# A change to a kernel

A Trainium2 kernel in raw Bass. Each change is traced through the code before it is run; then its result is given, and at the end why.

## The inputs

From the reference program:

~~~python
D_MODEL = 1024
BATCH = 1
SEQ = 256
DEPTH = 2
CHUNK = 64
Q_BLOCK = 128
EPS = 1e-6
N_EVEN = (DEPTH + 1) // 2
N_ODD = DEPTH // 2
A_HEADS = 8
A_NOPE = 64
A_ROPE = 32
A_V = 64
A_Q_LORA = 256
A_KV_LORA = 128
A_THETA = 10000.0
B_HEADS = 8
B_DH = 64
B_LEFT_CHUNKS = 8
B_BAND = B_LEFT_CHUNKS + 1
B_REL_CLIP = 128
EVEN_IN = A_Q_LORA + A_KV_LORA + A_ROPE + 3 * B_HEADS * B_DH
EVEN_MIX = A_HEADS * A_V + B_HEADS * B_DH
C_HEADS = 8
C_DH = 64
C_ROPE = C_DH // 4
ROPE_THETA = 500000.0
C_MIX = C_HEADS * 2 * C_DH
FF_DENSE = 2752
N_EXPERTS = 8
TOP_K = 2
FF_EXPERT = 3584
kernel_name = 'hybrid_mla_band_diffattn_moe_trunk'
_drawn_inputs = setup_inputs
def setup_inputs(seed: int = 0) -> dict:
    key = jax.random.key(seed)
    ks = iter(jax.random.split(key, 40))
    nrm = lambda shape, scale: jax.random.normal(next(ks), shape, jnp.float32) * scale
    gain = lambda shape: 1.0 + nrm(shape, 0.1)
    d = D_MODEL
    x = nrm((BATCH, SEQ, d), 1.0)
    positions = (jax.random.randint(next(ks), (BATCH, 1), 0, 8192, dtype=jnp.int32)
                 + jnp.arange(SEQ, dtype=jnp.int32)[None, :])
    return {
        'x': x,
        'positions': positions,
        'ev_norm_mix': gain((N_EVEN, d)),
        'ev_w_in': nrm((N_EVEN, d, EVEN_IN), d ** -0.5),
        'ev_g_cq': gain((N_EVEN, A_Q_LORA)),
        'ev_g_ckv': gain((N_EVEN, A_KV_LORA)),
        'ev_w_uq': nrm((N_EVEN, A_Q_LORA, A_HEADS, A_NOPE + A_ROPE), A_Q_LORA ** -0.5),
        'ev_w_ukv': nrm((N_EVEN, A_KV_LORA, A_HEADS, A_NOPE + A_V), A_KV_LORA ** -0.5),
        'ev_a_qnorm': gain((N_EVEN, A_NOPE + A_ROPE)),
        'ev_a_knorm': gain((N_EVEN, A_NOPE + A_ROPE)),
        'ev_b_qnorm': gain((N_EVEN, B_DH)),
        'ev_b_knorm': gain((N_EVEN, B_DH)),
        'ev_b_rel_bias': nrm((N_EVEN, B_HEADS, 2 * B_REL_CLIP + 1), 0.5),
        'ev_w_out': nrm((N_EVEN, EVEN_MIX, d), EVEN_MIX ** -0.5),
        'ev_norm_ff': gain((N_EVEN, d)),
        'ev_ff_gate': nrm((N_EVEN, d, FF_DENSE), d ** -0.5),
        'ev_ff_up': nrm((N_EVEN, d, FF_DENSE), d ** -0.5),
        'ev_ff_down': nrm((N_EVEN, FF_DENSE, d), FF_DENSE ** -0.5),
        'od_norm_mix': gain((N_ODD, d)),
        'od_w_qkv': nrm((N_ODD, d, 3 * C_MIX), d ** -0.5),
        'od_c_qnorm': gain((N_ODD, C_DH)),
        'od_c_knorm': gain((N_ODD, C_DH)),
        'od_lam_q1': nrm((N_ODD, C_DH), 0.1),
        'od_lam_k1': nrm((N_ODD, C_DH), 0.1),
        'od_lam_q2': nrm((N_ODD, C_DH), 0.1),
        'od_lam_k2': nrm((N_ODD, C_DH), 0.1),
        'od_c_subnorm': gain((N_ODD, 2 * C_DH)),
        'od_w_out': nrm((N_ODD, C_MIX, d), C_MIX ** -0.5),
        'od_norm_ff': gain((N_ODD, d)),
        'od_router': nrm((N_ODD, d, N_EXPERTS), d ** -0.5),
        'od_ex_gate': nrm((N_ODD, N_EXPERTS, d, FF_EXPERT), d ** -0.5),
        'od_ex_up': nrm((N_ODD, N_EXPERTS, d, FF_EXPERT), d ** -0.5),
        'od_ex_down': nrm((N_ODD, N_EXPERTS, FF_EXPERT, d), FF_EXPERT ** -0.5),
    }
def setup_inputs(seed=0):
    import zlib
    import numpy as np
    out = dict(_drawn_inputs(seed))
    spreads = {}
    factors = {'od_lam_k1': 8.0, 'od_lam_k2': 6.587}
    for name, (base, spread) in spreads.items():
        noise = np.random.default_rng([zlib.crc32(name.encode()), seed]).standard_normal(out[name].shape)
        drawn = base * np.exp(spread * noise) if base else spread * noise
        out[name] = __import__('jax').numpy.asarray(drawn.astype(out[name].dtype))
    for name, factor in factors.items():
        out[name] = (out[name] * factor).astype(out[name].dtype)
    return out
~~~

## The kernel

This version passes the check below. Parts that the changes do not touch are left out, as marked.

~~~python
import math
from contextlib import ExitStack
import numpy as np
import concourse.bass as bass
from concourse import mybir
F32 = mybir.dt.float32
F32R = mybir.dt.float32r
I32 = mybir.dt.int32
ALU = mybir.AluOpType
ACT = mybir.ActivationFunctionType
AX = mybir.AxisListType
P = 128
D = 1024
T = 256
# ... lines 15 to 22 left out
EVEN_IN = A_QL + A_KVL + A_ROPE + 3 * B_HEADS * B_DH
# ... lines 24 to 28 left out
C_HEADS, C_DH, C_ROPE = 8, 64, 16
C_MIX = C_HEADS * 2 * C_DH
C_GROUPS = 2 * C_HEADS
FF = 2752
E = 8
FE = 3584
N = 512
RAW = 7
SPLIT = 3
# ... lines 38 to 40 left out
ECH = FE // N
# ... lines 42 to 61 left out
def weight_stream():
# ... lines 63 to 66 left out
    for j in range(FCH + 1):
        if j < FCH:
            s += [("gate", j, 0), ("gate", j, 1), ("up", j, 0), ("up", j, 1)]
        if j >= 1:
            s += [("down", j - 1, u) for u in range(-(-min(4, FK - 4 * (j - 1)) // 2))]
    s += [("qkv", j, u) for j in range(3 * C_MIX // N) for u in range(2)]
    s += [("out1", 0, u) for u in range(DC // 2)]
    return s
def expert_stream():
    s = []
    for j in range(ECH + 1):
        if j < ECH:
            s += [("gate", j, 0), ("gate", j, 1), ("up", j, 0), ("up", j, 1)]
        if j >= 1:
            s += [("down", j - 1, 0), ("down", j - 1, 1)]
    return s
STREAM = weight_stream()
DENSE = len(STREAM)
EXPERT = expert_stream()
# ... lines 86 to 91 stand in the diff
    return n % NARROW if n < WIDE_FROM else (n - WIDE_FROM) % RAW
def before(n):
    found = [m for m in range(max(0, n - RAW - NARROW), n) if raw_of(m) == raw_of(n)]
    return found[-1] if found else None
def pieces(n):
    kind, j, u = STREAM[n]
    if kind in ("in", "gate", "up", "qkv"):
        total = {"in": EVEN_IN, "gate": FF, "up": FF, "qkv": 3 * C_MIX}[kind]
        return [(P, 0, 4 * min(N, total - j * N))]
# ... lines 101 to 105 left out
    if kind == "down" and (k + 2) * P > FF:
# ... lines 107 to 111 left out
def trunk(nc, w, out):
    with ExitStack() as ctx:
# ... lines 114 to 124 left out
        hT_hi = sb("hT_hi", [P, 4, T], F32R)
        hT_lo = sb("hT_lo", [P, 4, T], F32R)
# ... lines 127 to 198 left out
        u1 = carve(work, 0, TT, 3 * C_MIX)
        qtc, ktc = carve(work, 6144, C_HEADS, T), carve(work, 8192, C_HEADS, T)
        sqc = carve(work, 6144, TT, 2 * C_MIX)
        S1 = 8
        s1 = carve(work, 10240, S1, 384)
        sqo = u1[:, :, 0:C_MIX]
        pt1 = carve(work, C_MIX, 2, 384)
# ... lines 206 to 214 left out
        ps = ctx.enter_context(nc.psum_tensor("ps", [P, 8, N], F32))
# ... lines 216 to 231 left out
        unit_used = sem("unit_used")
# ... lines 233 to 256 left out
        proj_vec = [sem("proj_vec0"), sem("proj_vec1")]
# ... lines 258 to 312 left out
        hT_part = sem("hT_part")
        hT_ready = sem("hT_ready")
        y_act = sem("y_act")
        y_vec = sem("y_vec")
        scatter_psum = sem("scatter_psum")
        scatter_read = sem("scatter_read")
        stored = sem("stored")
        SCORE_BANKS = (0, 1, 6, 7)
# ... lines 321 to 326 stand in the diff
            return SCORE_BANKS[unit % len(SCORE_BANKS)]
        def output_bank(layer, n):
            per, width = (2, 2 * C_DH) if layer else (4, A_V)
            return 4 + n // per % 2, [t * per * width + n % per * width for t in range(TT)]
        n_gains = 17
        n_rows = 9
        IN_J = -(-EVEN_IN // N)
        QKV_J = 3 * C_MIX // N
        def cols(j, total):
            return j * N, min(N, total - j * N)
        def blocks(bank, n=4):
            return ps[:, bank, 0:n * P].rearrange("p (a b) -> p a b", b=P)
# ... lines 339 to 344 left out
        def _(sp):
# ... lines 346 to 362 left out
            def rows(n):
                kind, j, u = STREAM[n]
                if kind in ("in", "gate", "up", "qkv"):
                    src, total = {"in": (w_in, EVEN_IN), "gate": (ff_gate, FF), "up": (ff_up, FF),
                                  "qkv": (w_qkv, 3 * C_MIX)}[kind]
                    a, m = cols(j, total)
# ... lines 369 to 373 left out
                if kind in ("out0", "out1"):
# ... lines 375 to 390 left out
            def load_expert(i, e):
                for q, (kind, j, u) in enumerate(EXPERT):
                    sp.wait_ge(lo_ready, i * len(EXPERT) + DENSE + q - RAW + 1)
                    one = bass.ds(e, 1)
                    if kind == "down":
                        src = ex_down[one, :, 4 * j + 2 * u:4 * j + 2 * u + 2, :]
                    else:
                        src = (ex_gate if kind == "gate" else ex_up)[one, :, 4 * u:4 * u + 4, j * N:(j + 1) * N]
                    r = raw_of(DENSE + q)
                    dst = raw[:, r, :].rearrange("p (k n) -> p k n", k=2 if kind == "down" else 4)
# ... lines 401 to 433 left out
        def _(act):
# ... lines 435 to 450 left out
            def split_to(end):
                for n in range(done[0], min(end, DENSE)):
                    act.wait_ge(landed[raw_of(n)], 16 * landings(n))
                    if n >= SPLIT:
                        act.wait_ge(unit_used, n - SPLIT + 1)
                    for r, a, m in pieces(n):
                        ins = act.activation(w_hi[0:r, n % SPLIT, a:a + m], raw[0:r, raw_of(n), a:a + m], ACT.Copy)
                    ins.then_inc(hi_ready, 1)
                done[0] = max(done[0], end)
            def parts(c, dst, n=N):
                act.wait_ge(scaled_ready, c + 1)
                act.activation(dst, scaled[:, c % 2, 0:n].rearrange("p (a b) -> p a b", b=P), ACT.Copy).then_inc(parts_hi, 1)
# ... lines 463 to 482 left out
            def project(kind, layer, u, total, chunks):
                for j in chunks:
                    a, m = cols(j, total)
                    n = AT[kind, j, 1]
                    split_to(n + SPLIT + 1 if kind != "in" else min(n + SPLIT + 1, AT["out0", 0, 0]))
                    act.wait_ge(unit_used, n + 1)
                    act.activation(u[:, 0, a:a + m], ps[:, 4 + 2 * (j % 2), 0:m], ACT.Copy).then_inc(proj_act[layer], 1)
            def turn_q(f, dst, rows, col):
                act.wait_ge(qk_psum, f + 1)
                act.activation(dst, blocks(f % 4)[0:rows], ACT.Copy, scale=gcol[0:rows, col:col + 1]).then_inc(q_turned, 1)
# ... lines 493 to 498 left out
            def turn_p(head, pt):
# ... lines 500 to 502 left out
                act.activation(pt[:, head % 2, :], ps[:, 2 + head % 2, 0:384], ACT.Copy).then_inc(p_turned, 1)
            def turn_y(layer, half):
                for t in range(TT):
                    f = 2 * half + t
                    act.wait_ge(yT_psum, 4 * layer + f + 1)
                    scale = 1.0 if layer == 0 else gcol[:, G_SUB:G_SUB + 1]
                    act.activation(xT_hi[:, 4 * half:4 * half + 4, t * P:(t + 1) * P], blocks(f), ACT.Copy,
                                   scale=scale).then_inc(yT_hi, 1)
            norm_roots(0)
            split_to(1)
            norm_parts(0, 0)
            split_to(SPLIT)
            load_rows()
            act.wait_ge(rows_landed, 16 * n_rows)
            act.activation(router_hi[:, :, :], router[:, :, :], ACT.Copy).then_inc(router_split, 1)
            act.wait_ge(angles_ready, 1)
            act.activation(trig[:, :, :, :], turns[:, :, :, :], ACT.Sin).then_inc(trig_ready, 1)
            project("in", 0, u0, EVEN_IN, [0])
            act.wait_ge(proj_vec[0], 1)
# ... lines 522 to 527 left out
            for t in range(TT):
                parts(4 + t, cT(hT_hi, t), 3 * P)
            project("in", 0, u0, EVEN_IN, range(1, UP_AFTER))
            act.wait_ge(unit_used, AT["uq", 0, 0] + 1)
            for t in range(TT):
                for m, (a, n) in enumerate(((0, 512), (512, 256))):
                    act.activation(qa[:, t, a:a + n], ps[:, 2 * t + m, 0:n], ACT.Copy).then_inc(up_act, 1)
            split_to(AT["ukv", 0, 0] + SPLIT + 1)
# ... lines 536 to 540 left out
            split_to(AT["in", UP_AFTER, 0] + SPLIT + 1)
# ... lines 542 to 544 left out
            project("in", 0, u0, EVEN_IN, [UP_AFTER])
            act.wait_ge(proj_vec[0], UP_AFTER + 1)
# ... lines 547 to 550 left out
            project("in", 0, u0, EVEN_IN, range(UP_AFTER + 1, IN_J))
# ... lines 552 to 558 left out
            out0 = AT["out0", 0, 0]
            for i in range(A_HEADS + B_HEADS + TURN_LAG):
                if i in (4, 7, 10):
                    split_to(out0 + i // 3)
# ... lines 563 to 568 left out
            split_to(WIDE_FROM + SPLIT - 1)
            norm_roots(1)
            norm_parts(1, 6)
            split_to(WIDE_FROM + SPLIT)
            for j in range(FCH + 1):
                for t in range(TT):
                    if j < FCH:
                        split_to(AT["gate", j, t] + SPLIT + 1)
                    if j >= 1:
                        m = cols(j - 1, FF)[1]
                        whole, s = m // P, TT * (j - 1) + t
                        act.wait_ge(ff_turned, s + 1)
                        if m % P:
                            act.activation(hT_hi[0:m % P, whole, t * P:(t + 1) * P], ps[0:m % P, 3, whole * P:(whole + 1) * P], ACT.Copy)
                        act.activation(hT_hi[:, 0:whole, t * P:(t + 1) * P], blocks(3, whole), ACT.Copy).then_inc(ff_hT_hi, 1)
                if j < FCH:
                    m = cols(j, FF)[1]
                    act.wait_ge(unit_used, AT["gate", j, 1] + 1)
# ... lines 587 to 590 left out
                    split_to(AT["up", j, 1] + SPLIT + 1)
            last_down = AT["qkv", 0, 0] - 1
            split_to(last_down + SPLIT)
            norm_roots(2)
            split_to(last_down + SPLIT + 1)
            norm_parts(2, 10)
            for m in range(2):
                project("qkv", 1, u1, 3 * C_MIX, range(2 * m, 2 * m + 2))
                act.wait_ge(proj_vec[1], 2 * m + 2)
                act.wait_ge(proj_act[1], 2 * m + 2)
                act.activation(sqc[:, :, m * C_MIX:(m + 1) * C_MIX], u1[:, :, m * C_MIX:(m + 1) * C_MIX],
# ... lines 602 to 604 left out
            project("qkv", 1, u1, 3 * C_MIX, range(4, QKV_J))
# ... lines 606 to 627 left out
            split_to(DENSE)
            def split_unit(i, q):
                r = raw_of(DENSE + q)
                act.wait_ge(landed[r], i * (16 * len(EXPERT) // RAW) + 16 * (DENSE_LANDINGS[r] + q // RAW + 1))
                act.wait_ge(unit_used, i * len(EXPERT) + DENSE + q - SPLIT + 1)
                act.activation(w_hi[:, (DENSE + q) % SPLIT, :], raw[:, r, :], ACT.Copy).then_inc(hi_ready, 1)
            def gathered(i):
                for half in range(2):
                    act.wait_ge(scaled_ready, 2 * i + 18 + half + 1)
                    act.activation(xT_hi[:, 4 * half:4 * half + 4, 0:P], scaled[:, half, :].rearrange("p (a b) -> p a b", b=P),
                                   ACT.Copy).then_inc(parts_hi, 1)
            def outputs(i):
                act.wait_ge(unit_used, i * len(EXPERT) + DENSE)
                act.activation(ysb[:, 0:N], ps[:, 6, :], ACT.Copy).then_inc(y_act, 1)
            def expert(i, first_item=False):
                first = i * len(EXPERT) + DENSE
                if not first_item:
                    for q in range(SPLIT):
                        split_unit(i, q)
                    outputs(i)
                for q, (kind, j, u) in enumerate(EXPERT):
                    if q + SPLIT < len(EXPERT):
                        split_unit(i, q + SPLIT)
                    if kind == "gate" and u == 1:
                        if j >= 2:
                            act.wait_ge(prod_done, i * ECH + j - 1)
                        act.wait_ge(unit_used, first + q + 1)
                        act.activation(sil[:, j % 2, :], ps[:, 2 * (j % 2), :], ACT.Silu).then_inc(silu_done, 1)
                    if q == LAST_UP:
# ... lines 657 to 666 stand in the diff
            norm_parts(3, 14)
            split_unit(0, 2)
            act.wait_ge(gate_diff, 1)
            act.activation(gate_s[:, 5, :], gate_s[:, 4, :], ACT.Exp).then_inc(gate_exp, 1)
            gathered(0)
# ... lines 672 to 681 left out
        def _(dve):
# ... lines 683 to 688 left out
            def split_to(end):
                for n in range(done[0], min(end, DENSE)):
                    dve.wait_ge(hi_ready, n + 1)
                    for r, a, m in pieces(n):
                        ins = dve.tensor_tensor(w_lo[0:r, n % SPLIT, a:a + m], raw[0:r, raw_of(n), a:a + m],
                                                w_hi[0:r, n % SPLIT, a:a + m].bitcast(F32), ALU.subtract)
                    ins.then_inc(lo_ready, 1)
                done[0] = max(done[0], end)
            def scale(c, bank, n, first):
                dve.tensor_tensor(scaled[:, c % 2, 0:n * P].rearrange("p (a b) -> p a b", b=P), blocks(bank, n),
                                  gains(first, n, P), ALU.mult).then_inc(scaled_ready, 1)
            def low_part(c, lo, hi, n=4):
                dve.wait_ge(scaled_ready, c + 1)
                dve.wait_ge(parts_hi, c + 1)
                return dve.tensor_tensor(lo, scaled[:, c % 2, 0:n * P].rearrange("p (a b) -> p a b", b=P),
                                         hi.bitcast(F32), ALU.subtract)
            def norm_apply(k, first, c):
                for t in range(TT):
                    col = slice(2 * k + t, 2 * k + t + 1)
                    dve.wait_ge(root_ready, 2 * k + t + 1)
# ... lines 709 to 714 stand in the diff
                        dve.wait_ge(xT_psum, 4 * k + f + 1)
                        if f >= 2:
                            dve.wait_ge(xT_ready, 4 * k + f - 1)
                        scale(c + f, f, 4, first + 4 * (f % 2))
                    if f >= 1:
                        t, half = divmod(f - 1, 2)
                        v = (slice(None), slice(4 * half, 4 * half + 4), slice(t * P, (t + 1) * P))
                        low_part(c + f - 1, xT_lo[v], xT_hi[v]).then_inc(xT_ready, 1)
            def turn_gains():
                dve.wait_ge(gains_turned, 1)
                dve.tensor_copy(gcol[:, :], ps[:, 7, 0:G_ROWS]).then_inc(gains_ready, 1)
                dve.wait_ge(gains_ready, 1)
                dve.tensor_scalar(gcol[:, G_SUB:G_SUB + 1], gcol[:, G_SUB:G_SUB + 1], 1.0 - LAM_INIT, None,
# ... lines 728 to 738 stand in the diff
                dve.tensor_tensor(tmp[2], x2, cos, ALU.mult)
                link(dve.tensor_tensor(tmp[3], x1, sin, ALU.mult))
                dve.tensor_tensor(x1, tmp[0], tmp[1], ALU.subtract)
                link(dve.tensor_tensor(x2, tmp[2], tmp[3], ALU.add))
            def turn_k(f, dst, rows, col):
                dve.wait_ge(qk_psum, f + 1)
                dve.tensor_scalar(dst, blocks(f % 4)[0:rows], gcol[0:rows, col:col + 1], None, ALU.mult).then_inc(k_turned, 1)
# ... lines 746 to 756 left out
            def low_y(layer, half):
                for t in range(TT):
                    f = 2 * half + t
                    v = (slice(None), slice(4 * half, 4 * half + 4), slice(t * P, (t + 1) * P))
                    dve.wait_ge(yT_hi, 4 * layer + f + 1)
                    if layer == 0:
                        ins = dve.tensor_tensor(xT_lo[v], blocks(f), xT_hi[v].bitcast(F32), ALU.subtract)
                    else:
                        ins = dve.scalar_tensor_tensor(out=xT_lo[v], in0=blocks(f), scalar=gcol[:, G_SUB:G_SUB + 1],
                                                       in1=xT_hi[v].bitcast(F32), op0=ALU.mult, op1=ALU.subtract)
                    ins.then_inc(yT_ready, 1)
            def add_out(banks, last):
                dve.wait_ge(unit_used, last + 1)
                for n in range(4):
                    t, nn = divmod(n, 2)
                    dve.tensor_tensor(h[:, t, nn * N:(nn + 1) * N], h[:, t, nn * N:(nn + 1) * N],
# ... lines 773 to 801 left out
            split_to(SPLIT)
# ... lines 803 to 814 left out
            project("in", 0, u0, EVEN_IN, [0])
# ... lines 816 to 830 left out
            for t in range(TT):
                low_part(4 + t, cT(hT_lo, t), cT(hT_hi, t), 3).then_inc(c_ready, 1)
            project("in", 0, u0, EVEN_IN, range(1, UP_AFTER))
            dve.wait_ge(unit_used, AT["ukv", 0, 0] + 1)
# ... lines 835 to 837 left out
            split_to(AT["ukv", 0, 0] + SPLIT + 1)
# ... lines 839 to 842 left out
            split_to(AT["in", UP_AFTER, 0] + SPLIT + 1)
# ... lines 844 to 856 left out
            project("in", 0, u0, EVEN_IN, [UP_AFTER])
# ... lines 858 to 879 left out
            project("in", 0, u0, EVEN_IN, range(UP_AFTER + 1, IN_J))
            for t in range(TT):
                turn_k(8 + 2 * t + 1, ktb[:, :, t * P:(t + 1) * P], P, G_BK)
            def head_outputs(layer, g):
                per, width, step = (2, 2 * C_DH, 2) if layer else (4, A_V, 1)
                first = g * per
                dve.wait_ge(pv_done, 16 * layer + first + per)
                if not layer:
# ... lines 888 to 890 left out
                bank = output_bank(layer, first)[0]
# ... lines 892 to 894 left out
            out0 = AT["out0", 0, 0]
            for u in range(A_HEADS + B_HEADS):
                if u in (6, 9, 12):
                    split_to(out0 + u // 3 - 1)
# ... lines 899 to 910 left out
            split_to(WIDE_FROM + 2)
            add_out([4, 5, 6, 7], AT["out0", 0, DC // 2 - 1])
            norm_apply(1, G_FF0, 6)
            split_to(WIDE_FROM + SPLIT)
            for j in range(FCH + 1):
                for t in range(TT):
                    if j < FCH:
                        split_to(AT["gate", j, t] + SPLIT + 1)
                    if j >= 1:
                        m = cols(j - 1, FF)[1]
                        whole, s = m // P, TT * (j - 1) + t
                        dve.wait_ge(ff_hT_hi, s + 1)
                        if m % P:
                            v = (slice(0, m % P), whole, slice(t * P, (t + 1) * P))
                            dve.tensor_tensor(hT_lo[v], ps[0:m % P, 3, whole * P:(whole + 1) * P], hT_hi[v].bitcast(F32), ALU.subtract)
                        v = (slice(None), slice(0, whole), slice(t * P, (t + 1) * P))
                        dve.tensor_tensor(hT_lo[v], blocks(3, whole), hT_hi[v].bitcast(F32), ALU.subtract).then_inc(ff_hT, 1)
                if j < FCH:
                    m = cols(j, FF)[1]
                    split_to(AT["up", j, 0] + SPLIT + 1)
                    dve.wait_ge(unit_used, AT["up", j, 1] + 1)
# ... lines 932 to 934 left out
                    split_to(AT["up", j, 1] + SPLIT + 1)
            last_down = AT["qkv", 0, 0] - 1
            split_to(last_down + SPLIT)
            add_out([4, 5, 6, 7], last_down)
            norm_apply(2, G_MIX1, 10)
            split_to(last_down + SPLIT + 1)
# ... lines 941 to 944 left out
            for m in range(2):
                project("qkv", 1, u1, 3 * C_MIX, range(2 * m + (m > 0), 2 * m + 2))
                part = u1[:, :, m * C_MIX:(m + 1) * C_MIX].rearrange("p t (g d) -> p t g d", d=C_DH)
                dve.wait_ge(u_squared, 2 + m + 1)
                dve.tensor_reduce(part_groups(ss, m), sqc[:, :, m * C_MIX:(m + 1) * C_MIX].rearrange("p t (g d) -> p t g d", d=C_DH),
                                  AX.X, ALU.add).then_inc(u_sums, 1)
                project("qkv", 1, u1, 3 * C_MIX, [2 * m + 2])
# ... lines 952 to 955 left out
                    ins = dve.tensor_tensor(part[:, t], part[:, t], r.unsqueeze(2).to_broadcast([P, C_GROUPS, C_DH]), ALU.mult)
                link(ins)
                for t in range(TT):
                    rot = part[:, t, :, 0:C_ROPE]
                    ins = dve.tensor_tensor(rot, rot, gc_rot[:, m:m + 1, :].to_broadcast([P, C_GROUPS, C_ROPE]), ALU.mult)
# ... lines 961 to 967 stand in the diff
            def difference(i):
                dve.wait_ge(exp_done, 16 + 2 * i + 2)
                link(dve.reciprocal(rinv[:, 2 * i:2 * i + 2, :], psum_l[:, 2 * i:2 * i + 2, :]))
                link(dve.scalar_tensor_tensor(out=coef[:, i, :], in0=psum_l[:, 2 * i, :], scalar=lams[:, 5:6],
                                              in1=rinv[:, 2 * i + 1, :], op0=ALU.mult, op1=ALU.mult))
                a, b = (2 * i) % S1, (2 * i + 1) % S1
                for t, (c0, c1) in enumerate(((0, P), (P, 384))):
                    ins = dve.scalar_tensor_tensor(out=s1[:, a, c0:c1], in0=s1[:, b, c0:c1], scalar=coef[:, i, t:t + 1],
                                                   in1=s1[:, a, c0:c1], op0=ALU.mult, op1=ALU.add)
                ins.then_inc(diff_done, 1)
            for i in range(C_HEADS + DIFF_LAG):
                if i < C_HEADS:
# ... lines 980 to 985 stand in the diff
                    head_outputs(1, (i - 7) // 2)
            def output_norm(half):
                heads = xs[:, :, half * N:(half + 1) * N].rearrange("p t (g d) -> p t g d", d=2 * C_DH)
                squares = sqo[:, :, half * N:(half + 1) * N].rearrange("p t (g d) -> p t g d", d=2 * C_DH)
                dve.wait_ge(o_squared, half + 1)
# ... lines 991 to 1001 left out
            split_to(DENSE)
            add_out([4, 5, 6, 7], AT["out1", 0, DC // 2 - 1])
            def split_unit(i, q):
                dve.wait_ge(hi_ready, i * len(EXPERT) + DENSE + q + 1)
                k = (DENSE + q) % SPLIT
# ... lines 1007 to 1013 stand in the diff
            g, gs = gate_t, gate_s
            def per_token(a):
                return a.unsqueeze(2).to_broadcast([P, TT, E])
            link(dve.tensor_scalar(load8[:, 8, :], slots_f[:, 0:E], -1.0, float(E), ALU.mult, ALU.add))
            keys = load8[:, 8:9, :].to_broadcast([P, TT, E])
# ... lines 1019 to 1080 left out
            def gathered(i):
                for half in range(2):
                    dve.wait_ge(gather_psum, 2 * i + half + 1)
                    dve.tensor_tensor(scaled[:, half, :].rearrange("p (a b) -> p a b", b=P), blocks(2 + half),
                                      gains(G_FF1 + 4 * half, 4, P), ALU.mult).then_inc(scaled_ready, 1)
                for half in range(2):
                    v = (slice(None), slice(4 * half, 4 * half + 4), slice(0, P))
# ... lines 1088 to 1090 left out
            def outputs(i):
                dve.wait_ge(unit_used, i * len(EXPERT) + DENSE)
                dve.tensor_copy(ysb[:, N:D], ps[:, 7, :]).then_inc(y_vec, 1)
            def add_scattered(i, n):
                t, nn = divmod(n, 2)
                dve.wait_ge(scatter_psum, 4 * (i - 1) + n + 1)
                dve.tensor_tensor(h[:, t, nn * N:(nn + 1) * N], h[:, t, nn * N:(nn + 1) * N], ps[:, 2 + n, :],
                                  ALU.add).then_inc(scatter_read, 1)
            def expert(i, first_item=False):
                first = i * len(EXPERT) + DENSE
                if not first_item:
                    for q in range(SPLIT):
                        split_unit(i, q)
                    outputs(i)
                for q, (kind, j, u) in enumerate(EXPERT):
                    if q + SPLIT < len(EXPERT):
                        split_unit(i, q + SPLIT)
                    if not first_item:
                        if 1 <= q <= 4:
                            add_scattered(i, q - 1)
                        if q == 6:
                            dve.wait_ge(scatter_read, 4 * i)
# ... lines 1113 to 1122 stand in the diff
                        dve.wait_ge(unit_used, first + q + 1)
                        dve.tensor_tensor(prod[:, j % 2, :], sil[:, j % 2, :], ps[:, 2 * (j % 2) + 1, :], ALU.mult).then_inc(prod_done, 1)
                    if q == LAST_UP:
                        gathered(i + 1)
            select(0, False).then_inc(sel_ready, 1)
# ... lines 1128 to 1133 stand in the diff
            n_over = dve.value_load(over_i[0:1, SPARE:SPARE + 1], min_val=0, max_val=SPARE)
            for s in range(SPARE):
                with dve.If(n_over > s):
                    expert(E + s)
            outputs(n_over + E)
# ... lines 1139 to 1141 left out
        def _(pe):
            def split(n):
                pe.wait_ge(lo_ready, n + 1)
                k = {"uq": 2, "ukv": 1, "out0": 2, "out1": 2, "down": 2}.get(STREAM[n][0], 4)
                m = pieces(n)[0][2] if len(pieces(n)) == 1 else 2 * D
                return [x[:, n % SPLIT, 0:m].rearrange("p (k n) -> p k n", k=k) for x in (w_hi, w_lo)]
            def product(out, x_hi, x_lo, hi, lo, start, stop):
                pe.matmul(out, x_hi, hi, start=start, stop=False)
                pe.matmul(out, x_hi, lo, start=False, stop=False)
                return pe.matmul(out, x_lo, hi, start=False, stop=stop)
# ... lines 1152 to 1158 left out
            def project(layer, kind, total, k, chunks):
                for j in chunks:
                    m = cols(j, total)[1]
                    for u in range(2):
                        hi, lo = split(AT[kind, j, u])
                        for t in range(TT):
                            if j == 0:
                                pe.wait_ge(xT_ready, 4 * k + 2 * t + u + 1)
                            if u == 0 and layer == 0 and j >= UP_AFTER:
                                pe.wait_ge(up_vec, 2 * (j - UP_AFTER) + t + 1)
                            elif u == 0 and j >= 2:
                                pe.wait_ge((proj_act if t == 0 else proj_vec)[layer], j - 1)
                            tok = slice(t * P, (t + 1) * P)
                            for c in range(4):
                                k8 = 4 * u + c
                                ins = product(ps[:, 4 + (2 * j + t) % 4, 0:m], xT_hi[:, k8, tok], xT_lo[:, k8, tok],
                                              hi[:, c, :], lo[:, c, :], k8 == 0, k8 == DC - 1)
                        ins.then_inc(unit_used, 1)
                        if layer == 0 and (j, u) == (1, 0):
                            turn_compressed()
# ... lines 1179 to 1203 left out
            def weigh_values(layer, n, pt, v, width):
                head = 16 * layer + n
                bank, at = output_bank(layer, n)
                per = 2 if layer else 4
                pe.wait_ge(p_turned, head + 1)
                if n % per == 0 and n >= 2 * per:
                    pe.wait_ge(outputs_ready, 4 * layer + n // per - 1)
                p = pt[:, head % 2, :]
                out0, out1 = (ps[:, bank, a:a + width] for a in at)
                pe.matmul(out0, p[:, 0:P], v(0), start=True, stop=True)
                pe.matmul(out1, p[:, P:2 * P], v(0), start=True, stop=False)
                pe.matmul(out1, p[:, 2 * P:384], v(1), start=False, stop=True).then_inc(pv_done, 1)
            def out_projection(layer):
                def turn(half):
                    if layer:
                        pe.wait_ge(y_ready, half + 1)
                    else:
                        pe.wait_ge(outputs_ready, 2 * half + 2)
                    for t in range(TT):
                        for n in range(4):
                            c = 4 * half + n
                            ins = pe.transpose(ps[:, 2 * half + t, n * P:(n + 1) * P], xs[:, t, c * P:(c + 1) * P], ident[:, :])
                        ins.then_inc(yT_psum, 1)
                turn(0)
                pe.wait_ge(outputs_ready, 4 * layer + 4)
                for u in range(DC // 2):
                    if u == 1:
                        turn(1)
                    pe.wait_ge(yT_ready, 4 * layer + 2 * (u // 2) + 2)
                    hi, lo = split(AT[f"out{layer}", 0, u])
                    for c in range(2):
                        k = 2 * u + c
                        for n in range(4):
                            t, nn = divmod(n, 2)
                            tok, col = slice(t * P, (t + 1) * P), slice(nn * N, (nn + 1) * N)
                            ins = product(ps[:, 4 + n, :], xT_hi[:, k, tok], xT_lo[:, k, tok], hi[:, c, col], lo[:, c, col],
                                          k == 0, k == DC - 1)
                    ins.then_inc(unit_used, 1)
# ... lines 1242 to 1245 left out
            project(0, "in", EVEN_IN, 0, range(UP_AFTER))
            pe.wait_ge(c_ready, TT)
            hi, lo = split(AT["uq", 0, 0])
            for t in range(TT):
                for m, (a, n) in enumerate(((0, 512), (512, 256))):
                    for c in range(2):
                        ins = product(ps[:, 2 * t + m, 0:n], cT(hT_hi, t)[:, c, :], cT(hT_lo, t)[:, c, :],
                                      hi[:, c, a:a + n], lo[:, c, a:a + n], c == 0, c == 1)
            ins.then_inc(unit_used, 1)
            hi, lo = split(AT["ukv", 0, 0])
            for t in range(TT):
                pe.wait_ge(proj_act[0], t + 1)
                pe.wait_ge(proj_vec[0], t + 1)
                for m in range(2):
                    ins = product(ps[:, 4 + 2 * t + m, :], cT(hT_hi, t)[:, 2, :], cT(hT_lo, t)[:, 2, :],
                                  hi[:, 0, m * N:(m + 1) * N], lo[:, 0, m * N:(m + 1) * N], True, True)
            ins.then_inc(unit_used, 1)
            project(0, "in", EVEN_IN, 0, range(UP_AFTER, IN_J))
# ... lines 1264 to 1276 left out
            for i in range(heads + VALUE_LAG):
                if i < A_HEADS:
                    scores(i, lambda t: qta[0:A_QK, i, t * P:(t + 1) * P], lambda n: kta[0:A_QK, i, 0:n])
                elif i < heads:
                    pair, m = divmod(i - A_HEADS, 2)
                    r = slice(m * B_DH, (m + 1) * B_DH)
# ... lines 1283 to 1295 left out
            for j in range(FCH + 1):
                for part, kind in enumerate(("gate", "up")):
                    for u in range(2):
                        if j < FCH:
                            m = cols(j, FF)[1]
                            hi, lo = split(AT[kind, j, u])
                            for t in range(TT):
# ... lines 1303 to 1306 left out
                                if j == 0 and kind == "gate":
                                    pe.wait_ge(xT_ready, 4 + 2 * t + u + 1)
                                tok = slice(t * P, (t + 1) * P)
                                for c in range(4):
                                    k = 4 * u + c
                                    ins = product(ps[:, use % 3, 0:m], xT_hi[:, k, tok], xT_lo[:, k, tok], hi[:, c, :], lo[:, c, :],
                                                  k == 0, k == DC - 1)
                            ins.then_inc(unit_used, 1)
                        if kind == "gate" and j >= 1:
                            m, s = cols(j - 1, FF)[1], TT * (j - 1) + u
# ... lines 1317 to 1323 left out
                if j >= 1:
                    pe.wait_ge(ff_hT, TT * j)
                    for k in range(4 * (j - 1), min(4 * j, FK)):
                        if k % 2 == 0:
                            hi, lo = split(AT["down", j - 1, k % 4 // 2])
                        r = min(P, FF - k * P)
                        for n in range(4):
                            t, nn = divmod(n, 2)
                            tok, col = slice(t * P, (t + 1) * P), slice(nn * N, (nn + 1) * N)
                            ins = product(ps[:, 4 + n, :], hT_hi[0:r, k % 4, tok], hT_lo[0:r, k % 4, tok],
                                          hi[0:r, k % 2, col], lo[0:r, k % 2, col], k == 0, k == FK - 1)
                        if k % 2 == 1:
                            ins.then_inc(unit_used, 1)
            norm_turn(2)
            project(1, "qkv", 3 * C_MIX, 2, range(QKV_J))
            pe.wait_ge(qk_normed, 3)
            for t in range(TT):
                for half in range(2):
# ... lines 1342 to 1347 stand in the diff
                if i < C_HEADS:
                    for m in range(2):
                        r = slice(m * C_DH, (m + 1) * C_DH)
                        scores(16 + 2 * i + m, lambda t: qtc[r, i, t * P:(t + 1) * P], lambda n: ktc[r, i, 0:n])
                if TURN_LAG <= i < C_HEADS + TURN_LAG:
                    n = i - TURN_LAG
                    turn_p(16 + n, diff_done, n + 1, s1, 2 * n % S1)
                if i >= VALUE_LAG:
                    n = i - VALUE_LAG
                    weigh_values(1, n, pt1, lambda t: u1[:, t, 2 * C_MIX + n * P:2 * C_MIX + (n + 1) * P], 2 * C_DH)
# ... lines 1358 to 1361 left out
            for c in range(DC):
                ins = product(ps[0:E, 4, 0:T], router_hi[:, c, :], router_lo[:, c, :], xT_hi[:, c, :], xT_lo[:, c, :],
# ... lines 1364 to 1383 left out
            def scatter(i):
# ... lines 1385 to 1387 left out
                for n in range(4):
                    t, nn = divmod(n, 2)
                    pe.matmul(ps[:, 2 + n, :], wselT[:, t, :], ysb[:, nn * N:(nn + 1) * N], start=True, stop=True).then_inc(scatter_psum, 1)
            def expert(i, first_item=False):
                first = i * len(EXPERT) + DENSE
                def turn(j):
                    pe.wait_ge(prod_done, i * ECH + j + 1)
                    if j >= 2:
                        pe.wait_ge(hT_ready, i * ECH + j - 1)
                    elif not first_item:
                        pe.wait_ge(scatter_read, 4 * (i - 1) + 2 + j + 1)
                    if j == ECH - 1:
                        pe.wait_ge(wselT_ready, i + 1)
                    for n in range(4):
                        ins = pe.transpose(ps[:, 4 + j % 2, n * P:(n + 1) * P], prod[:, j % 2, n * P:(n + 1) * P], ident[:, :])
                    ins.then_inc(turn_done, 1)
# ... lines 1404 to 1411 stand in the diff
                    hi, lo = w_hi[:, k, :], w_lo[:, k, :]
                    if kind == "down":
# ... lines 1414 to 1420 stand in the diff
                        if j >= 2 and u == 0:
                            pe.wait_ge(prod_done if kind == "up" else silu_done, i * ECH + j - 1)
                        if j == 1 and u == 0 and not first_item:
                            pe.wait_ge(scatter_read, 4 * (i - 1) + (kind == "up") + 1)
                        for c in range(4):
                            col = slice(c * N, (c + 1) * N)
                            ins = product(ps[:, bank, :], xT_hi[:, 4 * u + c, 0:P], xT_lo[:, 4 * u + c, 0:P], hi[:, col], lo[:, col],
                                          u == 0 and c == 0, u == 1 and c == 3)
                    ins.then_inc(unit_used, 1)
                    if q == 1 and not first_item:
# ... lines 1431 to 1436 stand in the diff
                            ins = pe.transpose(ps[:, 4, t * P:(t + 1) * P], wsel[:, t, :], ident[:, :])
                        ins.then_inc(wselT_psum, 1)
                        gather(i + 1)
            pe.wait_ge(sel_ready, 1)
            gather(0)
# ... lines 1442 to 1479 left out
~~~

## The check

Each version is built for the chip and then run in the instruction-level simulator with its race detector on. The run must end, and the outputs must be finite and agree with the reference within bounds. A version can fail by a data race, a semaphore race, a deadlock, NaN or inf, wrong values, a read of memory that it has not written, or a refusal by the build. The simulator fills memory that was never written with NaN and refuses most reads of bytes that still belong to an earlier tile. The race detector takes semaphore waits and drains, with what follows from them, as order. Queue order serves between TensorE's matmuls and transposes, except in the row-tile case below; on another engine it does not order a compute instruction's write after an earlier compute instruction's read, whatever the distance. It also counts as data races, when nothing orders them, two engines on one PSUM bank and 32-partition quadrant, reads included; two matmuls from different row tiles of one tiling mode into one bank and quadrant; and two Pool instructions in which different Q7 cores both read or both write the same 16 partitions, the cores being counted from each operand's start partition. A wait on an engine's compute instruction covers its earlier compute instructions. Most reads of SBUF or PSUM bytes last written under another tensor's name are refused, padding included.

## Change 1, to the kernel above

~~~diff
--- before.py
+++ after.py
@@ -86,6 +86,7 @@
 AT = {item: n for n, item in enumerate(STREAM)}
 NARROW = 4
 WIDE_FROM = AT["gate", 0, 0]
+LAST_TURN = EXPERT.index(("down", ECH - 2, 0))
 LAST_UP = EXPERT.index(("up", ECH - 1, 1))
 assert len(EXPERT) % RAW == 0 and len(EXPERT) % SPLIT == 0
 def raw_of(n):
@@ -321,6 +322,8 @@
         DIFF_LAG, TURN_LAG, VALUE_LAG = 2, 3, 5
         def part_groups(x, m):
             return x[:, 0:TT * 2 * C_GROUPS].rearrange("p (t g) -> p t g", t=TT)[:, :, m * C_GROUPS:(m + 1) * C_GROUPS]
+        def side(j):
+            return slice(j % 2 * P, (j % 2 + 1) * P)
         def half_heads(x, half):
             return x[:, 0:TT * C_HEADS].rearrange("p (t g) -> p t g", t=TT)[:, :, half * C_HEADS // 2:(half + 1) * C_HEADS // 2]
         def score_bank(unit):
@@ -657,10 +660,10 @@
                         act.wait_ge(wselT_psum, i + 1)
                         act.activation(wselT, blocks(4, 2), ACT.Copy).then_inc(wselT_ready, 1)
                         gathered(i + 1)
-                    if (kind == "gate" and u == 1 and j >= 1) or (kind == "down" and u == 0 and j == ECH - 1):
-                        m = j - 1 if kind == "gate" else j
+                    if (kind == "gate" and u == 1 and j >= 1) or q == LAST_TURN:
+                        m = j - 1 if kind == "gate" else j + 1
                         act.wait_ge(turn_done, i * ECH + m + 1)
-                        act.activation(hT_hi[:, :, 0:P], blocks(4 + m % 2), ACT.Copy).then_inc(hT_part, 1)
+                        act.activation(hT_hi[:, :, side(m)], blocks(4 + m % 2), ACT.Copy).then_inc(hT_part, 1)
             split_unit(0, 0)
             norm_roots(3)
             split_unit(0, 1)
@@ -709,6 +712,7 @@
                     link(dve.reciprocal(rstd[:, col], root[:, col]))
                     dve.tensor_scalar(xs[:, t, :], h[:, t, :], rstd[:, col], None, ALU.mult).then_inc(xs_ready, 1)
                 if k == 0:
+                    split_to(1)
                     turn_gains()
                 for f in range(5):
                     if f < 4:
@@ -728,11 +732,13 @@
                                   ALU.mult).then_inc(gains_ready, 1)
             def project(kind, layer, u, total, chunks):
                 for j in chunks:
-                    a, m = cols(j, total)
                     n = AT[kind, j, 1]
                     split_to(n + SPLIT + 1 if kind != "in" else min(n + SPLIT + 1, AT["out0", 0, 0]))
-                    dve.wait_ge(unit_used, n + 1)
-                    dve.tensor_copy(u[:, 1, a:a + m], ps[:, 5 + 2 * (j % 2), 0:m]).then_inc(proj_vec[layer], 1)
+                    copy_out(kind, layer, u, total, j)
+            def copy_out(kind, layer, u, total, j):
+                a, m = cols(j, total)
+                dve.wait_ge(unit_used, AT[kind, j, 1] + 1)
+                dve.tensor_copy(u[:, 1, a:a + m], ps[:, 5 + 2 * (j % 2), 0:m]).then_inc(proj_vec[layer], 1)
             def rotate(x1, x2, cos, sin, tmp):
                 dve.tensor_tensor(tmp[0], x1, cos, ALU.mult)
                 dve.tensor_tensor(tmp[1], x2, sin, ALU.mult)
@@ -961,7 +967,7 @@
                 link(ins)
                 rotate(part[:, :, :, 0:NF_C], part[:, :, :, NF_C:C_ROPE], cos, sin, rot_c)
             dve.engine_nop().then_inc(qk_normed, 1)
-            project("qkv", 1, u1, 3 * C_MIX, range(5, QKV_J))
+            copy_out("qkv", 1, u1, 3 * C_MIX, QKV_J - 1)
             for t in range(TT):
                 for half in range(2):
                     turn_k(12 + 4 * t + 2 * half + 1, ktc[:, 4 * half:4 * half + 4, t * P:(t + 1) * P], P, G_CK)
@@ -980,6 +986,8 @@
                     for m in range(2):
                         scores(2 * i + m, 16 + 2 * i + m, s1, (2 * i + m) % S1, C_DH ** -0.5, [(0, 384, mask[:, :])],
                                16 + i - S1 // 2 if i >= S1 // 2 else None)
+                if i in (2, 4, 6):
+                    split_to(AT["out1", 0, 0] + i // 2)
                 if i >= DIFF_LAG:
                     difference(i - DIFF_LAG)
                 if i in (7, 9):
@@ -1007,7 +1015,7 @@
                 dve.tensor_tensor(w_lo[:, k, :], raw[:, raw_of(DENSE + q), :], w_hi[:, k, :].bitcast(F32),
                                   ALU.subtract).then_inc(lo_ready, 1)
             norm_apply(3, G_FF1, 14)
-            for q in range(SPLIT):
+            for q in range(SPLIT - 1):
                 split_unit(0, q)
             dve.memset(rank[:, :, ITEMS:ITEMS + 1], FAR)
             dve.memset(comb[:, :, ITEMS:ITEMS + 1], 0.0)
@@ -1113,10 +1121,10 @@
                     if kind == "up" and u == 1 and j == ECH // 2:
                         select(i, True)
                         select(i + 1, False).then_inc(sel_ready, 1)
-                    if (kind == "gate" and u == 1 and j >= 1) or (kind == "down" and u == 0 and j == ECH - 1):
-                        m = j - 1 if kind == "gate" else j
+                    if (kind == "gate" and u == 1 and j >= 1) or q == LAST_TURN:
+                        m = j - 1 if kind == "gate" else j + 1
                         dve.wait_ge(hT_part, i * ECH + m + 1)
-                        dve.tensor_tensor(hT_lo[:, :, 0:P], blocks(4 + m % 2), hT_hi[:, :, 0:P].bitcast(F32),
+                        dve.tensor_tensor(hT_lo[:, :, side(m)], blocks(4 + m % 2), hT_hi[:, :, side(m)].bitcast(F32),
                                           ALU.subtract).then_inc(hT_ready, 1)
                     if kind == "up" and u == 1:
                         dve.wait_ge(silu_done, i * ECH + j + 1)
@@ -1128,6 +1136,7 @@
             spare_items()
             dve.wait_ge(routed, 1)
             gathered(0)
+            split_unit(0, SPLIT - 1)
             expert(0, True)
             with dve.Fori(1, E) as i:
                 expert(i)
@@ -1342,6 +1351,7 @@
                     for m in range(2):
                         turn_heads(12 + 4 * t + 2 * half + m,
                                    lambda n: u1[:, t, m * C_MIX + (4 * half + n) * P:m * C_MIX + (4 * half + n + 1) * P], P)
+            pe.wait_ge(proj_vec[1], QKV_J)
             pe.wait_ge(q_turned, 10)
             pe.wait_ge(k_turned, 10)
             for i in range(C_HEADS + VALUE_LAG):
@@ -1404,8 +1414,6 @@
                 pe.wait_ge(xg_ready, 2 * i + 2)
                 for q, (kind, j, u) in enumerate(EXPERT):
                     if kind == "down" and u == 0:
-                        if j == ECH - 1:
-                            turn(j)
                         pe.wait_ge(hT_ready, i * ECH + j + 1)
                     pe.wait_ge(lo_ready, first + q + 1)
                     k = (DENSE + q) % SPLIT
@@ -1414,7 +1422,7 @@
                         for c in range(2):
                             for nn in range(2):
                                 col = slice(c * D + nn * N, c * D + (nn + 1) * N)
-                                ins = product(ps[:, 6 + nn, :], hT_hi[:, 2 * u + c, 0:P], hT_lo[:, 2 * u + c, 0:P], hi[:, col], lo[:, col],
+                                ins = product(ps[:, 6 + nn, :], hT_hi[:, 2 * u + c, side(j)], hT_lo[:, 2 * u + c, side(j)], hi[:, col], lo[:, col],
                                               j == 0 and u == 0 and c == 0, j == ECH - 1 and u == 1 and c == 1)
                     else:
                         bank = 2 * (j % 2) + (kind == "up")
@@ -1431,6 +1439,8 @@
                         scatter(i)
                     if kind == "gate" and u == 1 and j >= 1:
                         turn(j - 1)
+                    if q == LAST_TURN:
+                        turn(ECH - 1)
                     if q == LAST_UP:
                         pe.wait_ge(sel_ready, i + 2)
                         for t in range(TT):
~~~

### Trace

1. Hunks, in order.
 - `LAST_TURN`: a new constant, the position of `("down", ECH - 2, 0)` in `EXPERT`.
 - `side(j)`: a column slice, 0:128 for even j and 128:256 for odd j.
 - ACT expert: the last turned chunk is taken at `q == LAST_TURN`; `hT_hi` is written at `side(m)`. Touches banks 4/5, `turn_done`, `hT_part`.
 - DVE `norm_apply`: `split_to(1)` before `turn_gains()` for k = 0. Touches `w_lo` slot 0, `hi_ready`, `lo_ready`.
 - DVE `copy_out` is separated from `project`; the last qkv chunk calls it without a split.
 - DVE score loop: `split_to` at i = 2, 4, 6.
 - DVE `split_unit(0, q)`: two early, the third after `gathered(0)`.
 - DVE expert: `hT_lo` at `side(m)`, new position.
 - PE: an added `proj_vec[1]` wait; `turn(ECH - 1)` moves to the end of q == LAST_TURN; the down product reads `side(j)`.

2. Numbers. ECH = 3584/512 = 7. Units: j = 0 takes q 0..3, each j from 1 to 6 takes six from 4+6(j-1), j = 7 takes two. So gate(6,1) = 35, up(6,1) = 37 = `LAST_UP`, down(5,0) = 38 = `LAST_TURN`, down(5,1) = 39, down(6,·) = 40, 41. The length is 42, divisible by 7 and 3. `hT_hi` is `[P, 4, T]` with T = 256, so both sides are in bounds.

3. Are the semaphore totals per expert kept? Chunks 0..5 are turned at gate(1..6, 1), and chunk 6 once at q = 38 on PE, ACT (`m = j + 1` = 6) and DVE alike. Each engine handles m = 5 at q 35 before m = 6. `turn_done`, `hT_part` and `hT_ready` still rise by 7, so `i * ECH + m + 1` holds.

4. Can q = 38 deadlock? PE at 38 waits `hT_ready` 7i+6, given by DVE's m = 5 at q 35, and `lo_ready` first+39, given by `split_unit(i, 38)` at q 35. It increments `unit_used`, then runs `turn(6)`, which waits `prod_done` 7i+7 (DVE at q 37), `hT_ready` 7i+5 and `wselT_ready` i+1. ACT gives the last at q 37 after `wselT_psum`, which PE signals at q 37. ACT and DVE then finish `gathered(i + 1)`, depending on `gather_psum`, `scaled_ready` and `parts_hi`; PE issued the gather before q 38. The body of `gather` is left out, and the position of its call is unchanged. ACT at 38 first runs `split_unit(i, 41)`, whose wait is `unit_used` first+39; that is unit 38 itself, incremented before `turn(6)`. DVE waits `hi_ready` for 41, then `hT_part`. PE's q = 39 needs `lo_ready` first+40, made at q 36; q = 40 needs `hT_ready` 7i+7, made by DVE at 38. No cycle.

5. Does writing chunk 6 early overwrite operands still in use? Chunk 6 goes to side 0 while down(5,1) may still run. `hT_hi[:, 2 * u + c, side(j)]` with j = 5 reads columns 128:256. The last reader of side 0 was down(4,·), q 32 and 33, earlier on PE than `turn(6)`, and ACT waits `turn_done`. DVE's `hT_lo` follows through `hT_part`. With one shared half this move would have raced; the two sides are what separate it.

6. Ordinary trips: m = 2 writes side 0; `turn(2)` stands at gate(3,1), after down(1,·) and down(0,·), and waits `hT_ready` for chunk 0, so DVE's old read of `hT_hi` side 0 is also ordered. Next expert, m = 0, side 0: down(6,·) precedes it on PE, and PE waited `hT_ready` 7i+7. For m = 1, side 1, chunk 5 is equally past.

7. Bank 4 at the end. wsel transposes write bank 4 at q 37; chunk 4's reader there had finished, since PE waited `hT_ready` 7i+5 at q 32. ACT reads with `blocks(4, 2)` and `turn(6)` waits `wselT_ready`. ACT then reads bank 4, DVE reads it only after `hT_part`, so the two readers do not meet. The next writer is `scatter` at the next expert's q = 1, `ps[:, 2 + n, :]`, banks 2..5; PE has waited for chunk 6's `hT_ready` at q 40. Closed by that wait.

8. `prod` slot 0: `turn(6)` reads it, and the next write is the following expert's j = 0, after `dve.wait_ge(unit_used, first + q + 1)`, which covers the earlier transposes on PE. Ordered.

9. The early `split_to(1)`. DVE waits `hi_ready` 1. ACT issues `norm_roots(0)`, then `split_to(1)`, then `norm_parts(0, 0)`. DVE has already consumed both `root_ready` values, so ACT has passed `norm_roots(0)`; its unit-0 split waits only `landed`. No return path needs `turn_gains`. `done[0]` makes the later `split_to(SPLIT)` start at 1, so `lo_ready` is not counted twice.

10. The last qkv copy. QKV_J = 6. `project` for j = 4 runs `split_to(n + 4)`, with n = AT[qkv,4,1]; that covers qkv(5,0) = n+1, qkv(5,1) = n+2 and out1 unit 0 = n+3. PE's j = 5 therefore has its low halves. `copy_out` waits for unit qkv(5,1) and reads bank 5+2 = 7, where PE put t = 1: 4+(10+1)%4 = 7. The count of `proj_vec[1]` reaches 6, which the new PE wait asks for. DVE issues this copy with no dependence on the scores, so the wait ends.

11. Splits in the score loop. i = 2 asks out1+1, already done; i = 4 makes unit 1; i = 6 makes unit 2. Does ACT supply `hi_ready`? Its `project` for j = 5 still runs `split_to(out1 + 3)`, waiting at most `unit_used` = out1, all qkv units, before DVE's loop depends on scores. The slot of `w_lo` is free by the same `unit_used`, carried through `hi_ready`. Raw slots are refilled only after `lo_ready`. The consumers come in `out_projection(1)`, and the remainder is made by `split_to(DENSE)`.

12. The delayed `split_unit(0, 2)`. PE cannot need it before unit 2 of expert 0, which follows `xg_ready` from `gathered(0)`. ACT's half waits `landed` and `unit_used` = DENSE only. `lo_ready` stays in order: units 0, 1, then 2, then 3 in `expert(0, True)`. SP's q = 9 load now waits longer; q = 10 already waited for DENSE+4, inside the expert, so SP stalled in that load loop anyway. Lines between SP's loads and `routed` are left out.

13. Operand shapes: `side` slices give `[P, 4, 128]` against `blocks` of `[P, 4, 128]`, and stationary operands of 128 columns. These are legal, with one PSUM input per DVE instruction. Whether some left-out view lies in columns 128:256 of `hT_hi` or `hT_lo` in the expert phase cannot be seen; `wselT`'s declaration is among those lines.

14. Weighing. No printed line gives a race, a missing increment or a cycle. The riskiest access is chunk 6's write to `hT_hi` and `hT_lo` while down(5,1) runs, closed by `side(j)` in the product and PE's `turn_done` following down(4,·). The remaining doubt lies in unseen aliases. The forecast is that the version passes.

Verdict before the run: it passes the check (chance of passing: 87 in 100).

### Result

The version passed the check.

## Why change 1 passed

A near version failed with a data race:

~~~text
PsumBankConflict: PSUM bank conflict (core 0): PE WRITE(ps) and the earlier DVE READ(ps) both use PSUM bank 7, partitions 0-31, and nothing orders them: the earlier instruction is DVE instruction #324 and engine PE is only synchronized with DVE instructions through #321.
Prior Instruction I-3449 : DVE TensorCopy wait:S[unit_used]>=61 out=[dt.float32@work_set+5632:[[13760, 128], [1, 512]]] in=[dt.float32@ps_set+3584:[[4096, 128], [1, 512]]]  update:S[proj_vec1]++1
[cut]
~~~

From that version to this one:

~~~diff
--- before.py
+++ after.py
@@ -733,9 +733,11 @@
             def project(kind, layer, u, total, chunks):
                 for j in chunks:
-                    a, m = cols(j, total)
                     n = AT[kind, j, 1]
                     split_to(n + SPLIT + 1 if kind != "in" else min(n + SPLIT + 1, AT["out0", 0, 0]))
-                    dve.wait_ge(unit_used, n + 1)
-                    dve.tensor_copy(u[:, 1, a:a + m], ps[:, 5 + 2 * (j % 2), 0:m]).then_inc(proj_vec[layer], 1)
+                    copy_out(kind, layer, u, total, j)
+            def copy_out(kind, layer, u, total, j):
+                a, m = cols(j, total)
+                dve.wait_ge(unit_used, AT[kind, j, 1] + 1)
+                dve.tensor_copy(u[:, 1, a:a + m], ps[:, 5 + 2 * (j % 2), 0:m]).then_inc(proj_vec[layer], 1)
             def rotate(x1, x2, cos, sin, tmp):
                 dve.tensor_tensor(tmp[0], x1, cos, ALU.mult)
@@ -966,8 +968,8 @@
                 rotate(part[:, :, :, 0:NF_C], part[:, :, :, NF_C:C_ROPE], cos, sin, rot_c)
             dve.engine_nop().then_inc(qk_normed, 1)
+            copy_out("qkv", 1, u1, 3 * C_MIX, QKV_J - 1)
             for t in range(TT):
                 for half in range(2):
                     turn_k(12 + 4 * t + 2 * half + 1, ktc[:, 4 * half:4 * half + 4, t * P:(t + 1) * P], P, G_CK)
-            project("qkv", 1, u1, 3 * C_MIX, range(5, QKV_J))
             def difference(i):
                 dve.wait_ge(exp_done, 16 + 2 * i + 2)
@@ -985,4 +987,6 @@
                         scores(2 * i + m, 16 + 2 * i + m, s1, (2 * i + m) % S1, C_DH ** -0.5, [(0, 384, mask[:, :])],
                                16 + i - S1 // 2 if i >= S1 // 2 else None)
+                if i in (2, 4, 6):
+                    split_to(AT["out1", 0, 0] + i // 2)
                 if i >= DIFF_LAG:
                     difference(i - DIFF_LAG)
@@ -1348,4 +1352,5 @@
                         turn_heads(12 + 4 * t + 2 * half + m,
                                    lambda n: u1[:, t, m * C_MIX + (4 * half + n) * P:m * C_MIX + (4 * half + n + 1) * P], P)
+            pe.wait_ge(proj_vec[1], QKV_J)
             pe.wait_ge(q_turned, 10)
             pe.wait_ge(k_turned, 10)
~~~

The place most easily broken is PSUM bank 7. For the last qkv chunk, j = 5, PE puts the second token block in 4 + 11 % 4 = 7, and DVE reads it in `copy_out` from `5 + 2 * (j % 2)` = 7. Bank 7 is also the last of `SCORE_BANKS = (0, 1, 6, 7)`; unit 19 (i = 1, m = 1) is the first layer-1 score there.

Here `pe.wait_ge(proj_vec[1], QKV_J)` makes PE wait for the sixth copy before any score. The copy also stands ahead of the `turn_k` loop, so `pe.wait_ge(k_turned, 10)` covers it under the check's rule that a wait on an engine's compute instruction covers its earlier compute instructions. Either order should satisfy the checker: the copy's place alone served the original kernel, which passed without this wait, while the wait alone was not run.

The near version has `project("qkv", 1, u1, 3 * C_MIX, range(5, QKV_J))` after the `turn_k` loop and lacks PE's wait for `proj_vec[1]` to reach `QKV_J` before the scores. Its message names I-3449, a DVE TensorCopy that increments `proj_vec1`, as instruction #324, with PE synchronized only through #321, likely the last `turn_k`. The PE writer is cut, likely a score. The rule comes from the check and message; the PSUM page makes such a collision a hardware error. The original kernel was protected by the copy preceding `turn_k`.

The trace in hindsight. The forecast was right. Step 10 comes nearest to the decisive place: it finds the copy, bank 7, the count of 6 and the new PE wait, but asks only whether that wait ends. It leaves out the next writer of bank 7, the scores, and so does not say what the wait protects. Step 14 names the `hT_hi` move as riskiest; that access is properly closed by `side(j)`, yet the near run's fault lay at bank 7. The pass settles, in the simulator, the doubt of step 13 about unseen views of `hT_hi` and `hT_lo`, and the left-out lines of `gather` and of SP that steps 4 and 12 leaned on.

To carry over. When a PSUM evacuation moves past the instructions whose semaphore the bank's next writer waits on, find that next writer and check that one of its waits covers the moved read.
